# A change to a kernel

A Trainium2 kernel in raw Bass for eight cores. Each change is traced through the code before it is run; then its result is given, and at the end why.

## The inputs

From the reference program:

~~~python
D_MODEL = 1024
BATCH = 8
SEQ = 2048
DEPTH = 1
ATTN_WIDTH = 512
HEAD_DIM = 64
N_DIFF_HEADS = ATTN_WIDTH // (2 * HEAD_DIM)
CONV_WIDTH = 512
CONV_KERNEL = 31
N_BUCKETS = 32
MAX_DISTANCE = 128
Q_BLOCK = 128
LN_EPS = 1e-5
DEEPNORM_ALPHA = (2.0 * DEPTH) ** 0.25
DEEPNORM_BETA = (8.0 * DEPTH) ** -0.25
D_IN = 4 * ATTN_WIDTH + 3 * CONV_WIDTH + 2 * D_MODEL
SPLITS = (ATTN_WIDTH, 2 * ATTN_WIDTH, 3 * ATTN_WIDTH, 4 * ATTN_WIDTH,
          4 * ATTN_WIDTH + 2 * CONV_WIDTH, 4 * ATTN_WIDTH + 3 * CONV_WIDTH)
kernel_name = "hybrid_diffattn_conformer_gated_deepnorm"
def setup_inputs(seed: int = 0) -> dict:
    key = jax.random.key(seed)
    ks = jax.random.split(key, 16)
    f32 = jnp.float32
    x = jax.random.normal(ks[0], (BATCH, SEQ, D_MODEL), f32)
    w_in = jax.random.normal(ks[1], (DEPTH, D_MODEL, D_IN), f32) * D_MODEL ** -0.5
    col_scale = jnp.ones((D_IN,), f32).at[2 * ATTN_WIDTH:3 * ATTN_WIDTH].set(DEEPNORM_BETA)
    w_in = w_in * col_scale
    lambda_qk = jax.random.normal(ks[2], (DEPTH, 4, HEAD_DIM), f32) * 0.1
    subln_w = 1.0 + 0.02 * jax.random.normal(ks[3], (DEPTH, 2 * HEAD_DIM), f32)
    w_attn_proj = jax.random.normal(ks[4], (DEPTH, ATTN_WIDTH, D_MODEL), f32) * ATTN_WIDTH ** -0.5 * DEEPNORM_BETA
    conv_w = jax.random.normal(ks[5], (DEPTH, CONV_KERNEL, CONV_WIDTH), f32) * CONV_KERNEL ** -0.5
    conv_b = 0.02 * jax.random.normal(ks[6], (DEPTH, CONV_WIDTH), f32)
    conv_ln_g = 1.0 + 0.02 * jax.random.normal(ks[7], (DEPTH, CONV_WIDTH), f32)
    conv_ln_b = 0.02 * jax.random.normal(ks[8], (DEPTH, CONV_WIDTH), f32)
    w_conv_proj = jax.random.normal(ks[9], (DEPTH, CONV_WIDTH, D_MODEL), f32) * CONV_WIDTH ** -0.5 * DEEPNORM_BETA
    b_conv_proj = 0.02 * jax.random.normal(ks[10], (DEPTH, D_MODEL), f32)
    w_out = jax.random.normal(ks[11], (DEPTH, D_MODEL, D_MODEL), f32) * D_MODEL ** -0.5 * DEEPNORM_BETA
    post_ln_g = 1.0 + 0.02 * jax.random.normal(ks[12], (DEPTH, D_MODEL), f32)
    post_ln_b = 0.02 * jax.random.normal(ks[13], (DEPTH, D_MODEL), f32)
    rel_bias = 0.5 * jax.random.normal(ks[14], (N_BUCKETS, N_DIFF_HEADS), f32)
    return {"x": x, "w_in": w_in, "lambda_qk": lambda_qk, "subln_w": subln_w,
            "w_attn_proj": w_attn_proj, "conv_w": conv_w, "conv_b": conv_b,
            "conv_ln_g": conv_ln_g, "conv_ln_b": conv_ln_b, "w_conv_proj": w_conv_proj,
            "b_conv_proj": b_conv_proj, "w_out": w_out, "post_ln_g": post_ln_g,
            "post_ln_b": post_ln_b, "rel_bias": rel_bias}
~~~

## The kernel

This version passes the check below. Parts that the changes do not touch are left out, as marked.

~~~python
import math
from contextlib import ExitStack
import numpy as np
import concourse.bass as bass
import concourse.mybir as mybir
from concourse.ap import AP
from concourse.bass_utils import run_bass_kernel_spmd
F32 = mybir.dt.float32
BF16 = mybir.dt.bfloat16
AF = mybir.ActivationFunctionType
ALU = mybir.AluOpType
N_CORES = 8
SEQ = 2048
D_MODEL = 1024
CONV_K = 31
NQ = 8
LN_EPS = 1e-5
LAMBDA_INIT = 0.8 - 0.6 * math.exp(-0.3 * 0)
ALPHA = (2.0 * 1) ** 0.25
# ... lines 20 to 26 stand in the diff
        self.dma = dma
        self.deps = []
# ... lines 29 to 34 stand in the diff
        self.sig_val = 0
        self.prev_ring = None
class Sched:
    ENGS = ("pe", "act", "dve", "pool", "sp")
# ... lines 39 to 44 stand in the diff
        self.q = {e: [] for e in self.ENGS}
        self.last_write = {}
# ... lines 47 to 54 stand in the diff
            if lw is not None:
                deps.append(lw)
            deps.extend(self.readers.get(k, ()))
        for r in reads:
            lw = self.last_write.get(r)
            if lw is not None:
                deps.append(lw)
        for w in writes:
            lw = self.last_write.get(w)
            if lw is not None:
                deps.append(lw)
            deps.extend(self.readers.get(w, ()))
        for b in banks:
            lt = self.bank_last.get(b)
            if lt is not None:
                if lt.eng != eng:
                    deps.append(lt)
                op.order.append(lt)
        seen = set()
        for p in deps:
            if id(p) in seen or p is op:
                continue
            seen.add(id(p))
            op.order.append(p)
            if (not p.dma) and p.eng == eng and eng == "pe":
                continue
            p.signal = True
            op.deps.append(p)
        for r in reads:
            self.readers.setdefault(r, []).append(op)
        for w in writes:
            self.last_write[w] = op
            self.readers[w] = []
        for b in banks:
            self.bank_last[b] = op
        op.us = us if us is not None else self.DMA_US[eng] if dma else self.US[eng]
        op.pos = len(self.q[eng])
        op.fixed = self.fixed
        self.q[eng].append(op)
        return op
    def arrange(self):
        todo = {e: list(self.q[e]) for e in self.ENGS}
        done = {}
        free = {e: 0.0 for e in self.ENGS}
        lane = {"pool": 3.0, "sp": 3.0}
        out = {e: [] for e in self.ENGS}
        ready = {}
        def ready_at(op):
            t = ready.get(id(op))
            if t is None:
                t = 0.0
                for p in op.order:
                    x = done.get(id(p))
                    if x is None:
                        return None
                    if p.eng != op.eng or p.dma:
                        x += 0.13
                    if x > t:
                        t = x
# ... lines 114 to 119 stand in the diff
                cand = []
                for n, op in enumerate(todo[e][:self.AHEAD[e]]):
                    if n > 0 and op.fixed:
                        break
                    t = ready_at(op)
                    if t is not None:
                        cand.append((max(t, free[e]), op))
                choice[e] = None
                if cand:
                    first = min(c[0] for c in cand)
                    cand = [c for c in cand if c[0] <= first + 0.1]
                    choice[e] = cand[0]
            e = min((x for x in self.ENGS if choice[x] is not None), key=lambda x: choice[x][0])
            t, op = choice[e]
# ... lines 134 to 139 stand in the diff
                done[id(op)] = lane[e] + 0.7
            else:
                done[id(op)] = free[e] + (0.16 if e == "pe" else 0.05)
        self.q = out
    def emit(self):
        nc = self.nc
        with ExitStack() as es:
            sems = {}
            for e in ("pe", "act", "dve", "pool", "sp"):
                sems[("c", e)] = es.enter_context(nc.semaphore("c_" + e))
            for e in ("sp", "pool"):
                for i in range(self.RING):
                    sems[("d", e, i)] = es.enter_context(nc.semaphore("d_%s_%d" % (e, i)))
            for e in self.ENGS:
# ... lines 154 to 156 left out
                for op in self.q[e]:
                    if op.dma:
                        slot = nd % self.RING
                        op.sem_key = ("d", e, slot)
                        op.sig_val = 16 * (nd // self.RING + 1)
                        op.prev_ring = ring_last.get(slot)
                        ring_last[slot] = op
                        nd += 1
                    elif op.signal:
                        cnt += 1
                        op.sem_key = ("c", e)
                        op.sig_val = cnt
            block = es.enter_context(nc.Block())
            def run(ename):
                def body(eng):
                    waited = {}
                    for op in self.q[ename]:
                        need = {}
                        for p in op.deps:
                            if need.get(p.sem_key, 0) < p.sig_val:
                                need[p.sem_key] = p.sig_val
                        if op.dma and op.prev_ring is not None:
                            p = op.prev_ring
                            if need.get(p.sem_key, 0) < p.sig_val:
                                need[p.sem_key] = p.sig_val
                        for k, v in need.items():
                            if waited.get(k, 0) < v:
                                eng.wait_ge(sems[k], v)
                                waited[k] = v
                        ins = op.fn(eng)
                        if op.dma:
                            ins.then_inc(sems[op.sem_key], 16)
                        elif op.signal:
                            ins.then_inc(sems[op.sem_key], 1)
# ... lines 191 to 253 left out
def host_prep(inputs, T, D):
    KC = D // 128
# ... lines 256 to 290 left out
def build(T=SEQ, D=D_MODEL):
    KC = D // 128
    NTB = T // 128
    NTT = T // 512
    NH2 = D // 512
    SCALE = 64 ** -0.5
# ... lines 297 to 323 left out
    S = Sched(nc)
    A = Arena(nc, 16512, 229344)
    pdd = [nc.alloc_psum_tensor("pd%d" % i, [128, 1024], F32) for i in range(4)]
    ps = [pdd[k // 2][:, (k % 2) * 512:(k % 2) * 512 + 512] for k in range(8)]
    pd = [pdd[2], pdd[3]]
    psb = [p.bitcast(BF16) for p in ps]
    def B(i):
        return ("ps", i)
    xT = A.alloc("xT", [128, KC, T], BF16)
    oaT = A.alloc("oaT", [128, 4, T], BF16)
    upad = A.alloc("upad", [128, 4, T + 32], BF16)
    ucT = upad
# ... lines 336 to 347 left out
    hg = A.alloc("hg", [128, 4], F32)
    hb = A.alloc("hb", [128, 4], F32)
# ... lines 350 to 361 left out
    UW = 540
    NU4 = 2
    u4 = [A.alloc("u4", [128, 4, UW], BF16) for _ in range(NU4)]
    qT = [A.alloc("qT", [128, T], BF16) for _ in range(2)]
    kT = [A.alloc("kT", [128, T], BF16) for _ in range(2)]
    vaug = A.alloc("vaug", [128, NTB, 4, 130], BF16)
    ycf_off = A.p
    ycf = [A.alloc("ycf", [128, 4, 512], F32), A.alloc_at("ycf", [128, 4, 512], F32, wab_off)]
# ... lines 370 to 373 left out
    var_sb = A.alloc("var_sb", [128, 512], F32)
    rstd_c = A.alloc("rstd_c", [128, 512], F32)
    NTH = 4
    th = [A.alloc("th", [128, 512], F32) for _ in range(NTH)]
    NPT = 4
    pT2 = [A.alloc("pT", [128, 2, 512], BF16) for _ in range(NPT)]
    BT8 = A.alloc("BT8", [128, 4, 2, 128], BF16)
    epi_off = A.p
    NOB = 2
    osb = [A.alloc("osb", [128, 8, 130], F32) for _ in range(NOB)]
    rs = [A.alloc("rs", [128, 8], F32) for _ in range(NOB)]
# ... lines 385 to 389 left out
    NSGA = 4
# ... lines 391 to 404 left out
    def load_wh(h):
        s = h % 2
        S.add("pool", lambda e: e.dma_start(out=wh[s][:, :, :], in_=wh_d[h - 1]),
              writes=[("wh", s)] + [("whc", s, kk) for kk in range(4)], dma=4.9)
    def piece_wh(k):
        S.add("pool", lambda e: e.dma_start(out=wh[0][:, 2 * k:2 * k + 2, :], in_=wh0_d[k]), writes=[("whc", 0, k)], dma=1.25)
    def wh_keys(h):
        return [("wh", h % 2)] + [("whc", h % 2, k) for k in range(4)]
    def load_wab(m):
        S.add("pool", lambda e: e.dma_start(out=wab[m % 2][:, :, :], in_=wab_d[m]), writes=[("wab", m % 2)], dma=3.3)
    def load_xT(t):
        S.add("pool", lambda e: e.dma_start(out=xT[:, :, t * 512:(t + 1) * 512], in_=xt_d[t - 2]), writes=[("xT", t)], dma=6.6)
    def piece_xT(t, k):
        S.add("pool", lambda e: e.dma_start(out=xT[:, 2 * k:2 * k + 2, t * 512:(t + 1) * 512], in_=xt0_d[t][k]),
              writes=[("xTc", t, k)], dma=1.65)
    def xT_keys(t):
        return [("xT", t)] if t > 1 else [("xTc", t, k) for k in range(4)]
# ... lines 422 to 425 left out
    def piece_wv(k):
        S.add("pool", lambda e: e.dma_start(out=wv[:, 2 * k:2 * k + 2, :], in_=wv_d[k]), writes=[("wvc", k)], dma=1.65)
    for k in range(4):
        piece_xT(0, k)
        piece_wv(k)
# ... lines 431 to 442 stand in the diff
             (convw, convw_d, "convw"), (convb, convb_d, "convb"), (clng, clng_d, "clng"), (clnb, clnb_d, "clnb"),
             (bcp, bcp_d, "bcp")]
    for tt, src, key in small:
        if len(tt.shape) == 3:
            S.add("sp", (lambda tt=tt, src=src: lambda e: e.dma_start(out=tt[:, :, :], in_=src[:, :, :]))(), writes=[key], dma=3.0)
        else:
            S.add("sp", (lambda tt=tt, src=src: lambda e: e.dma_start(out=tt[:, :], in_=src))(), writes=[key], dma=3.0)
# ... lines 450 to 458 left out
    for i in range(NU4):
        S.add("dve", us=0.15, fn=lambda e, i=i: e.memset(u4[i][96:128, :, UW - 1:UW], 0.0), writes=[("u4z", i)])
    def setup():
        S.add("dve", us=0.15, fn=lambda e: e.memset(relb[32:33, :], 1.0), writes=["relb1"])
        for h in range(4):
            S.add("dve", us=0.2, fn=(lambda h=h: lambda e: e.tensor_copy(lhsg[h][:, :], relb[:, h:h + 1].to_broadcast([33, 128])))(),
                  reads=["relb", "relb1"], writes=[("lhsg", h)])
        S.add("dve", us=0.17, fn=lambda e: e.tensor_scalar(out=subw8[:, :], in0=subw8[:, :], scalar1=0.5 * (1.0 - LAMBDA_INIT), scalar2=None,
                                               op0=ALU.mult), reads=["subw8"], writes=["subw8"])
        S.add("dve", us=0.17, fn=lambda e: e.tensor_tensor(out=lamp[:, 0:64], in0=lamt[:, 0:64], in1=lamt[:, 64:128], op=ALU.mult),
              reads=["lamt"], writes=["lamp0"])
        S.add("dve", us=0.17, fn=lambda e: e.tensor_tensor(out=lamp[:, 64:128], in0=lamt[:, 128:192], in1=lamt[:, 192:256], op=ALU.mult),
              reads=["lamt"], writes=["lamp1"])
        S.add("dve", us=0.17, fn=lambda e: e.reduce_sum(out=lams[:, 0:1], in_=lamp[:, 0:64], axis=mybir.AxisListType.X),
              reads=["lamp0"], writes=["lams0"])
        S.add("dve", us=0.17, fn=lambda e: e.reduce_sum(out=lams[:, 1:2], in_=lamp[:, 64:128], axis=mybir.AxisListType.X),
              reads=["lamp1"], writes=["lams1"])
        S.add("act", us=0.17, fn=lambda e: e.activation(out=lams[:, 2:4], in_=lams[:, 0:2], func=AF.Exp), reads=["lams0", "lams1"],
              writes=["lams2"])
        S.add("dve", us=0.17, fn=lambda e: e.scalar_tensor_tensor(out=neglam[:, :], in0=lams[:, 3:4], scalar=-LAMBDA_INIT, in1=lams[:, 2:3],
                                                      op0=ALU.add, op1=ALU.subtract), reads=["lams2"], writes=["neglam"])
    def late_tables():
        S.add("dve", us=0.2, fn=lambda e: e.tensor_scalar(out=convw[:, :, :], in0=convw[:, :, :], scalar1=0.5, scalar2=None, op0=ALU.mult),
              reads=["convw"], writes=["convw"])
        S.add("dve", us=4.4, fn=lambda e: e.tensor_tensor(out=w4[:, :, :, :].rearrange("p g q c -> p (g q) c"),
                                               in0=eye32[:, :].unsqueeze(1).to_broadcast([128, 16 * NQ, 32]),
                                               in1=convw[:, :, :].rearrange("p g q -> p (g q)").unsqueeze(2).to_broadcast([128, 16 * NQ, 32]),
                                               op=ALU.mult),
              reads=[("eye32", q) for q in range(4)] + ["convw"], writes=["w4"])
        for dst, src, key, fac in ((hg, clng, "clng", 0.5), (hb, clnb, "clnb", 0.5), (qg, clng, "clng", 0.25), (qb, clnb, "clnb", 0.25)):
            S.add("dve", us=0.17, fn=lambda e, dst=dst, src=src, fac=fac: e.tensor_scalar(out=dst[:, :], in0=src[:, :], scalar1=fac, scalar2=None,
                                                                              op0=ALU.mult), reads=[key], writes=["clnf"])
    def do(f, *a):
        return lambda: f(*a)
# ... lines 493 to 496 left out
    def copy_on(eng, out, in_):
        if eng == "act":
            return lambda e: e.copy(out=out, in_=in_)
        return lambda e: e.tensor_copy(out, in_)
# ... lines 501 to 510 left out
    def qk_unit(which, h, t, bank, eng):
        mm_fm(wh[h % 2], 0 if which == "qT" else 128, t, bank, wh_keys(h))
        sink_qk(qT if which == "qT" else kT, which, h, t, bank, eng)
    pcount = [0]
    def rot_bank():
        pcount[0] += 1
        return 4 + (pcount[0] - 1) % 4
    def v_unit(n):
        bank = rot_bank()
        def mm(e):
            ins = None
            for c in range(KC):
                ins = e.matmul(ps[bank][:, :], xT[:, c, n * 128:(n + 1) * 128], wv[:, c, :], start=(c == 0), stop=(c == KC - 1))
            return ins
        S.add("pe", us=1.73, fn=mm, reads=wv_keys + xT_keys(n // 4), banks=[B(bank)])
        sink_v(n, bank)
    def sink_v(n, bank):
        eng = evac_engine()
# ... lines 529 to 531 left out
    def flush_bt8():
        while bt8_pending:
            bt8_pending.pop(0)()
    def g_step(h):
        gb = 2 + h % 2
        S.add("pe", us=0.95, fn=lambda e: e.matmul(ps[gb][:, 0:384], lhsg[h][:, :], ohs[:, :], start=True, stop=True),
              reads=[("lhsg", h), "ohs"], banks=[B(gb)])
        S.add("dve", us=0.17, fn=lambda e: e.tensor_copy(grep[h % 2][:, 383:384], ps[gb][:, 382:383]), writes=[("gfar", h % 2)], banks=[B(gb)])
        S.add("dve", lambda e: e.tensor_scalar(out=grep[h % 2][:, 0:383], in0=ps[gb][:, 0:383], scalar1=grep[h % 2][:, 383:384], scalar2=None,
                                               op0=ALU.subtract), reads=[("gfar", h % 2)], writes=[("grep", h % 2)], banks=[B(gb)])
        S.add("sp", lambda e: e.dma_start(out=gscr.ap()[h * 128:(h + 1) * 128, :], in_=grep[h % 2][:, :]),
              reads=[("grep", h % 2), ("gfar", h % 2)], writes=[("gscr", h)], dma=5.0)
        for dist in range(2):
            src = AP(gscr, h * 128 * 384 + dist * 128 + 127, [[383, 128], [1, 128]])
            S.add("sp", (lambda src=src, dist=dist: lambda e: e.dma_start(out=btf[2 * h + dist][:, :], in_=src))(), reads=[("gscr", h)],
                  writes=[("btf", 2 * h + dist)], dma=5.0)
            bt8_pending.append((lambda dist=dist: lambda: S.add(
                "dve", lambda e: e.tensor_scalar(out=BT8[:, h, dist, :], in0=btf[2 * h + dist][:, :], scalar1=8.0, scalar2=None, op0=ALU.mult),
                reads=[("btf", 2 * h + dist)], writes=[("BT8", h, dist)]))())
    thc = [0]
    th_busy = set()
    def next_th():
        for k in range(NTH):
            i = (thc[0] + k) % NTH
            if i not in th_busy:
                break
        assert i not in th_busy
        thc[0] = i + 1
# ... lines 560 to 571 stand in the diff
            S.add("dve", lambda e: e.scalar_tensor_tensor(out=sga[s][:, :], in0=th[i][:, :], scalar=1.0, in1=ps[bank][:, :],
                                                          op0=ALU.add, op1=ALU.mult),
                  reads=[("th", i)], writes=[("sga", s)], banks=[B(bank)])
        return i, fin
    def ga_unit(h, t):
        mm_fm(wh[h % 2], 256, t, FB, wh_keys(h))
        later(1, sink_ga(h, t, FB)[1])
    for t in range(2):
        tok = slice(t * 512, (t + 1) * 512)
        acc = [(4 + n, (lambda c, n=n: xT[:, c, t0 + n * 128:t0 + (n + 1) * 128]), (lambda c: wv[:, c, :]), "wvc") for n in range(4)
               for t0 in (t * 512,)]
        acc += [(1 + i, (lambda c, i=i: wh[0][:, c, i * 128:(i + 1) * 128]), (lambda c, tok=tok: xT[:, c, tok]), "whc") for i in range(3)]
        for k in range(4):
            for bank, left_, right, wk in acc:
                def mm0(e, k=k, bank=bank, left_=left_, right=right):
                    ins = None
                    for c in (2 * k, 2 * k + 1):
                        ins = e.matmul(ps[bank][:, :], left_(c), right(c), start=(c == 0), stop=(c == KC - 1))
                    return ins
                S.add("pe", us=0.43, fn=mm0, reads=[("xTc", t, k), ("wvc", k) if wk == "wvc" else ("whc", 0, k)], banks=[B(bank)])
        for n in range(4):
            sink_v(4 * t + n, 4 + n)
# ... lines 594 to 608 stand in the diff
    def later(k, f):
        late.append((cur_step[0] + k, f))
    def run_late(upto):
        while True:
            due = [x for x in late if x[0] <= upto]
            if not due:
                return
            x = min(due, key=lambda y: y[0])
            late.remove(x)
            x[1]()
    bth = {}
    def b_unit(m, t):
        i = next_th()
# ... lines 622 to 628 stand in the diff
        bank = rot_bank()
        mm_fm(wab[m % 2], 128, t, bank, [("wab", m % 2)])
        S.add("dve", lambda e: e.scalar_tensor_tensor(out=upad[:, m, 30 + t * 512:30 + (t + 1) * 512], in0=th[i][:, :], scalar=1.0,
                                                      in1=ps[bank][:, :], op0=ALU.add, op1=ALU.mult),
              reads=[("th", i)], writes=[("u", m, t), ("ut", m, t)], banks=[B(bank)])
    u4c = [0]
    u4slot = {}
    def load_u4(t, cc):
        sl = u4c[0] % NU4
        u4c[0] += 1
        u4slot[(t, cc)] = sl
        for gl in range(4):
            for sh in range(4):
                w = UW if sh < 3 else UW - 1
                S.add("sp", lambda e, gl=gl, sh=sh, w=w: e.dma_start(
                    out=u4[sl][32 * sh:32 * sh + 32, gl, 0:w],
# ... lines 645 to 651 stand in the diff
        def cv(e):
            ins = None
            for q in range(NQ):
                for gl in range(4):
                    ins = e.matmul(ps[FB][32 * gl:32 * gl + 32, :], w4[:, 4 * cc + gl, q, :],
                                   u4[sl][:, gl, 4 * q:4 * q + 512], start=(q == 0), stop=(q == NQ - 1))
            return ins
        S.add("pe", us=1.8, fn=cv, reads=["w4", ("u4z", sl), ("u4all", sl)], banks=[B(FB)])
        yb = ycf[t % 2]
        yk = ("ycf", t % 2, cc)
        def evict():
            S.add("dve", lambda e: e.tensor_scalar(out=yb[:, cc, :], in0=ps[FB][:, :], scalar1=convb[:, cc:cc + 1], scalar2=None, op0=ALU.add),
                  reads=["convb"], writes=[yk], banks=[B(FB)], after=table_keys + ab_keys if t < 2 else [])
        def casts():
            cast_done.add((t, cc))
            S.add("pool", us=0.65, fn=lambda e: e.tensor_copy(ybf[:, cc, :], yb[:, cc, :]), reads=[yk], writes=[("ybf", cc)], after=table_keys if t == 0 else [])
            S.add("act", lambda e: e.activation(out=ysq[:, cc, :], in_=yb[:, cc, :], func=AF.Square),
                  reads=[yk], writes=[("ysq", cc)], after=table_keys if t == 0 else [])
        later(1, evict)
        later(2, casts)
        nxt = conv_order.index((t, cc)) + NU4
        if nxt < len(conv_order):
            load_u4(*conv_order[nxt])
    cast_done = set()
    silu_done = set()
    def mean_unit(t):
        assert all((t, cc) in cast_done for cc in range(4))
        def stats(e):
            ins = None
            for cc in range(4):
                ins = e.matmul(ps[FB][:, :], onesdiv[:, :], ybf[:, cc, :], start=(cc == 0), stop=(cc == 3))
            return ins
        S.add("pe", us=0.87, fn=stats, reads=[("ybf", cc) for cc in range(4)] + ["onesdiv"], banks=[B(FB)])
        S.add("act", lambda e: e.copy(out=mean_sb[:, :], in_=ps[FB][:, :]), writes=["mean_sb"], banks=[B(FB)])
        def mean_sq():
            cast_done.add(("mean", t))
            S.add("dve", lambda e: e.tensor_tensor(out=var_sb[:, :], in0=mean_sb[:, :], in1=mean_sb[:, :], op=ALU.mult),
                  reads=["mean_sb"], writes=["var_sb"])
        later(1, mean_sq)
    def var_unit(t):
        yb = ycf[t % 2]
        def stats(e):
            ins = None
            for cc in range(4):
                ins = e.matmul(ps[FB][:, :], onesdiv[:, :], ysq[:, cc, :], start=(cc == 0), stop=(cc == 3))
            return ins
        S.add("pe", us=0.87, fn=stats, reads=[("ysq", cc) for cc in range(4)] + ["onesdiv"], banks=[B(FB)])
        def variance():
            assert ("mean", t) in cast_done
            S.add("dve", lambda e: e.scalar_tensor_tensor(out=var_sb[:, :], in0=ps[FB][:, :], scalar=LN_EPS, in1=var_sb[:, :],
# ... lines 702 to 708 stand in the diff
            S.add("dve", lambda e: e.tensor_tensor(out=yb[:, cc, :], in0=yb[:, cc, :], in1=mean_sb[:, :], op=ALU.subtract),
                  reads=["mean_sb"], writes=[("ycf", t % 2, cc)])
        def scale(cc):
            S.add("pool", lambda e: e.tensor_tensor(out=yb[:, cc, :], in0=yb[:, cc, :], in1=rstd_c[:, :], op=ALU.mult),
# ... lines 713 to 719 stand in the diff
        def affine(cc):
            S.add("dve", lambda e: e.tensor_scalar(out=yb[:, cc, :], in0=yb[:, cc, :], scalar1=qg[:, cc:cc + 1], scalar2=qb[:, cc:cc + 1],
                                                   op0=ALU.mult, op1=ALU.add), reads=["clnf"], writes=[("ycf", t % 2, cc)])
        def silu(cc, j):
            silu_done.add((t, cc))
# ... lines 725 to 732 stand in the diff
            later(1 + cc, do(centre, cc))
            later(3 + cc, do(scale, cc))
            later(4 + cc, do(act, cc))
    def gc_unit(t, cc, rot=False):
        i = next_th()
# ... lines 738 to 744 stand in the diff
            S.add("dve", lambda e: e.scalar_tensor_tensor(out=th[i][:, :], in0=th[i][:, :], scalar=1.0, in1=ps[bank][:, :],
                                                          op0=ALU.add, op1=ALU.mult),
                  reads=[("th", i)], writes=[("th", i)], banks=[B(bank)])
            S.add("pool", lambda e: e.tensor_tensor(out=u, in0=u, in1=th[i][:, :], op=ALU.mult),
                  reads=[("th", i)], writes=[("ucT", cc, t)])
        if rot:
# ... lines 751 to 757 left out
    def load_wg(m, after=()):
        S.add("pool", lambda e: e.dma_start(out=wg[m][:, :, :], in_=wg_d[m]), writes=[("wg", m)], dma=3.3, after=after)
    def load_wgc():
        S.add("pool", lambda e: e.dma_start(out=wv[:, :, :], in_=wgc_d[:, :, :]), writes=["wgc"], dma=6.6, after=wv_keys)
    def load_wap():
        S.add("pool", lambda e: e.dma_start(out=wap[:, :, :], in_=wap_d), writes=["wap"], dma=6.6,
              after=[("u4all", sl) for sl in range(NU4)] + [("u4z", sl) for sl in range(NU4)])
    def load_wcp():
        S.add("pool", lambda e: e.dma_start(out=wcp[:, :, :], in_=wcp_d), writes=["wcp"], dma=6.6, after=["w4"])
# ... lines 767 to 778 stand in the diff
    def gc_units(t, rot=False):
        return [do(gc_unit, t, cc, rot) for cc in range(4)]
    def ga_units(h):
        return [do(ga_unit, h, t) for t in torder if (h, t) not in sgac]
    def spread(a, b):
        out = []
        na, nb = len(a), len(b)
        i = j = 0
        while i < na or j < nb:
            if j >= nb or (i < na and i * nb <= j * na):
                out.append(a[i])
                i += 1
            else:
                out.append(b[j])
                j += 1
        return out
    def chain(*fs):
# ... lines 796 to 826 stand in the diff
    info = {}
    pending = []
    deferred_tr = []
    ACCB = [0, 1, 2]
    def acc_loc(c, rr):
        a = c * 4 + rr
        return ACCB[a // 3], (a % 3) * 130, (a % 3 == 0)
    def emit_scores(i):
# ... lines 835 to 837 left out
        ncol = 512 - c0
        sb = [4 + (i % 2) * 2, 5 + (i % 2) * 2]
        hs = h % 2
        def sc(e):
            ins = None
            for c in range(2):
                pr = slice(c * 64, (c + 1) * 64)
                ins = e.matmul(ps[sb[c]][:, 0:ncol], kT[hs][pr, j * 128:(j + 1) * 128],
                               qT[hs][pr, t * 512 + c0:(t + 1) * 512], start=True, stop=True)
            for c in range(2):
                for dist in range(2):
# ... lines 849 to 852 left out
                    ins = e.matmul(ps[sb[c]][:, off:off + 128], ident[:, :], BT8[:, h, dist, :], start=False, stop=True,
                                   skip_group_check=True)
            return ins
        n_near = 2 * sum(1 for dist in range(2) if 4 * t <= j + dist < 4 * t + 4)
        near = [("BT8", h, dist) for dist in range(2) if 4 * t <= j + dist < 4 * t + 4]
        S.add("pe", us=0.33 * ncol / 512 + 0.07 * n_near, fn=sc, reads=[("kT", hs, j // 4), ("qT", hs, t), "ident"] + near,
              banks=[B(sb[0]), B(sb[1])])
# ... lines 860 to 866 stand in the diff
        h, t, j = steps[i]
        r, c0, pi = info.pop(i)
        def pv(e, banks=ACCB):
            ins = None
            for c in range(2):
                for rr in range(r, 4):
                    bank, col, first = acc_loc(c, rr)
                    if bank not in banks:
                        continue
                    ins = e.matmul(ps[bank][:, col:col + 130], pT2[pi][:, c, rr * 128 - c0:(rr + 1) * 128 - c0],
                                   vaug[:, j, h, :], start=(j == 0 and first), stop=(j == 4 * t + rr), skip_group_check=True)
            return ins
        for banks in ([[b] for b in ACCB] if j == 0 else [ACCB]):
            S.add("pe", us=0.07 * (8 - 2 * r) / (3 if j == 0 else 1), fn=lambda e, banks=banks: pv(e, banks), reads=[("pT", pi), ("v", j), ("vones", j)], banks=[B(b) for b in banks])
        if j == 4 * t + 3:
            tile_epilogue(h, t)
    def tile_epilogue(h, t):
        ob = tcount[0] % NOB
        tb = tcount[0] % NOAB
        tcount[0] += 1
# ... lines 887 to 898 stand in the diff
        def bc(x):
            return x.unsqueeze(2).to_broadcast([128, 4, 128])
        def c_o1():
            S.add("dve", lambda e: e.tensor_tensor(out=od[ob][:, :, :], in0=osb_[:, 0:4, 0:128], in1=bc(rs[ob][:, 0:4]), op=ALU.mult),
                  reads=[("rs", ob)] + okeys, writes=[("od", ob)])
            S.add("pool", lambda e: e.tensor_tensor(out=osb_[:, 4:8, 0:128], in0=osb_[:, 4:8, 0:128], in1=bc(rs[ob][:, 4:8]), op=ALU.mult),
                  reads=[("rs", ob)] + okeys, writes=[("o2", ob)])
        def c_o2():
            S.add("dve", lambda e: e.tensor_tensor(out=od[ob][:, :, :], in0=od[ob][:, :, :], in1=osb_[:, 4:8, 0:128], op=ALU.add),
                  reads=[("o2", ob)], writes=[("od", ob)])
            S.add("pool", lambda e: e.tensor_tensor(out=osb_[:, 0:4, 0:128], in0=od[ob][:, :, :], in1=od[ob][:, :, :], op=ALU.mult),
                  reads=[("od", ob)], writes=[("o1", ob)])
        def c_ssq():
            S.add("dve", lambda e: e.reduce_sum(out=ssq[ob][:, :], in_=osb_[:, 0:4, 0:128], axis=mybir.AxisListType.X),
                  reads=[("o1", ob)], writes=[("ssq", ob)])
            S.add("dve", us=0.17, fn=lambda e: e.tensor_scalar(out=rstd[ob][:, :], in0=ssq[ob][:, :], scalar1=1.0 / 128.0, scalar2=LN_EPS,
                                                   op0=ALU.mult, op1=ALU.add),
                  reads=[("ssq", ob)], writes=[("rstd", ob)])
            S.add("pool", us=1.0, fn=lambda e: e.tensor_tensor(out=rstd[ob][:, :], in0=rstd[ob][:, :], in1=mhalf[:, 0:4], op=ALU.pow),
                  reads=[("rstd", ob), "mhalf"], writes=[("rstd", ob)])
        def c_f1():
            S.add("dve", lambda e: e.tensor_tensor(out=od[ob][:, :, :], in0=od[ob][:, :, :], in1=bc(rstd[ob][:, 0:4]), op=ALU.mult),
                  reads=[("rstd", ob)], writes=[("od", ob)])
        def c_f2():
            S.add("dve", lambda e: e.tensor_tensor(out=oab[tb][:, :, :], in0=od[ob][:, :, :],
                                                   in1=subw8[:, :].unsqueeze(1).to_broadcast([128, 4, 128]), op=ALU.mult),
                  reads=[("od", ob), "subw8"], writes=[("oab", tb)])
            deferred_tr.append((cur_step[0] + 2, c_tr))
        chunks.extend([c_o1, None, c_o2, None, c_ssq, None, c_f1, c_f2])
        def c_tr():
            def tro(e):
                ins = None
                for rr in range(4):
                    ins = e.transpose(psb[FB][:, rr * 128:(rr + 1) * 128], oab[tb][:, rr, :], ident[:, :])
# ... lines 933 to 939 stand in the diff
    def drain(k):
        while k > 0 and pending:
            ch = pending[0]
            f = ch.pop(0)
            if f is not None:
                f()
            k -= 1
            if not ch:
                pending.pop(0)
# ... lines 949 to 954 left out
    for i in range(len(steps) + LOOK):
        cur_step[0] = i
        if i < len(steps):
            h = steps[i][0]
            if i % per_head == 0:
                for g in range(h):
                    while groups[g]:
                        groups[g].pop(0)()
# ... lines 963 to 1008 left out
        return list(dict.fromkeys(k for a, b, keys in att if a < hi and lo < b for k in keys))
# ... lines 1010 to 1020 left out
    NSL = 6
# ... lines 1022 to 1039 left out
    unit = [0]
# ... lines 1041 to 1050 left out
    def merge_unit(m, ti, lo, hi):
        t = morder[ti]
        bk, sl = next_banks()
# ... lines 1054 to 1067 left out
        S.add("pe", mmC, reads=[("wg", m), "wap", "wcp"] + [("oaT", c, t) for c in range(4)] + [("ucT", c, t) for c in range(4)],
              banks=[B(b) for b in bk], us=5.2 * w / 512)
        for i, sg in ((0, sg1), (1, sg2)):
            S.add("act", lambda e, i=i, sg=sg: e.activation(out=sg[sl][:, 0:w], in_=ps[bk[i]][:, 0:w], func=AF.Sigmoid), writes=[("sg%d" % (i + 1), sl)],
                  banks=[B(bk[i])], after=over("sg%d" % (i + 1), sl) if m < 2 and ti == 0 else [], us=0.15 + 0.45 * w / 512)
# ... lines 1073 to 1078 left out
        S.add("pool", lambda e: e.tensor_tensor(out=mt[:, m, lo:hi], in0=sg1[sl][:, 0:w], in1=sg2[sl][:, 0:w], op=ALU.add),
              reads=[("sg1", sl), ("sg2", sl)], writes=[("mg", m, ti % 2, lo)],
              after=(over("mergedT", ti) if ti < 2 else []) + ([("mg", m, ti % 2, 0)] if lo > 0 else []), us=0.1 + 1.2 * w / 512)
        advance()
    def block_stages(k, b0):
        n = blocks[k]
        sl = k % NSL
        xs = k % NXR
        hk = [("hres", sl)]
        def resid():
            S.add("dve", lambda e: e.scalar_tensor_tensor(out=hres[sl][:, :], in0=xres[xs][:, :], scalar=ALPHA, in1=pdd[b0 // 2][:, :],
                                                          op0=ALU.mult, op1=ALU.add, accum_out=bst[sl][:, 0:1]), us=1.25,
                  reads=[("xres", xs)], writes=hk + [("bst0", sl)], banks=[B(b0), B(b0 + 1)],
                  after=over("hres", sl) + over("bst", sl) + over("nmr", sl) if k < NSL else [])
# ... lines 1093 to 1190 left out
    S.fixed = True
# ... lines 1192 to 1213 left out
~~~

## The check

Each version is built for the chip and then run in the instruction-level simulator with its race detector on. The run must end, and the outputs must be finite and agree with the reference within bounds. A version can fail by a data race, a semaphore race, a deadlock, NaN or inf, wrong values, a read of memory that it has not written, or a refusal by the build. The simulator fills memory that was never written with NaN and refuses most reads of bytes that still belong to an earlier tile. The race detector takes semaphore waits and drains, with what follows from them, as order. Queue order serves between TensorE's matmuls and transposes, except in the row-tile case below; on another engine it does not order a compute instruction's write after an earlier compute instruction's read, whatever the distance. It also counts as data races, when nothing orders them, two engines on one PSUM bank and 32-partition quadrant, reads included; two matmuls from different row tiles of one tiling mode into one bank and quadrant; and two Pool instructions in which different Q7 cores both read or both write the same 16 partitions, the cores being counted from each operand's start partition. A wait on an engine's compute instruction covers its earlier compute instructions. Most reads of SBUF or PSUM bytes last written under another tensor's name are refused, padding included.

## Change 1, to the kernel above

~~~diff
--- before.py
+++ after.py
@@ -20,7 +20,7 @@
 NEG = -30000.0
 _DBG = {}
 class _Op:
-    __slots__ = ("eng", "fn", "deps", "order", "us", "pos", "fixed", "dma", "signal", "sem_key", "sig_val", "prev_ring")
+    __slots__ = ("eng", "fn", "deps", "order", "us", "pos", "fixed", "tab", "dma", "signal", "sem_key", "sig_val", "prev_ring")
     def __init__(self, eng, fn, dma):
         self.eng = eng
         self.fn = fn
@@ -29,6 +29,7 @@
         self.order = []
         self.us = 0.0
         self.fixed = False
+        self.tab = None
         self.pos = 0
         self.signal = False
         self.sem_key = None
@@ -39,6 +40,7 @@
     RING = 24
     US = {"pe": 1.73, "act": 0.6, "dve": 0.69, "pool": 1.3, "sp": 0.1}
     DMA_US = {"pool": 0.75, "sp": 0.55}
+    TABLE_US = 1.28
     AHEAD = {"pe": 14, "act": 10, "dve": 16, "pool": 10, "sp": 1}
     def __init__(self, nc):
         self.nc = nc
@@ -47,8 +49,9 @@
         self.readers = {}
         self.bank_last = {}
         self.fixed = False
-    def add(self, eng, fn, reads=(), writes=(), banks=(), dma=False, after=(), us=None):
+    def add(self, eng, fn, reads=(), writes=(), banks=(), dma=False, after=(), us=None, tab=None):
         op = _Op(eng, fn, dma)
+        op.tab = tab
         deps = []
         for k in after:
             lw = self.last_write.get(k)
@@ -114,6 +117,7 @@
                 ready[id(op)] = t
             return t
         choice = {e: None for e in self.ENGS}
+        table = None
         stale = set(self.ENGS)
         while any(todo.values()):
             for e in self.ENGS:
@@ -134,6 +138,10 @@
             todo[e].remove(op)
             out[e].append(op)
             free[e] = t + op.us
+            if op.tab is not None:
+                if op.tab != table:
+                    free[e] += self.TABLE_US
+                table = op.tab
             if op.dma:
                 start = max(free[e] + 1.3, lane[e])
                 lane[e] = start + op.dma
@@ -431,12 +439,13 @@
         piece_wh(k)
     for k in range(4):
         piece_xT(1, k)
+    load_wab(0)
     load_xT(2)
-    load_wab(0)
     load_xT(3)
     load_wab(1)
+    load_wh(1)
     wv_keys = [("wvc", k) for k in range(4)]
-    S.add("sp", lambda e: e.nop(), reads=[("whc", 0, 3)])
+    S.add("sp", lambda e: e.nop(), reads=[("xT", 2)])
     S.add("sp", lambda e: e.dma_start(out=relb[0:32, :], in_=relb_d[:, :]), writes=["relb"], dma=3.0)
     S.add("sp", lambda e: e.dma_start(out=ohs[:, :], in_=oh_d[:, :]), writes=["ohs"], dma=3.0)
     small = [(subw8, subln_d.partition_broadcast(128), "subw8"), (lamt, lam_d.partition_broadcast(128), "lamt"),
@@ -560,12 +569,13 @@
         th_busy.add(i)
         return i
     sgac = {}
+    sga_free = list(range(NSGA))
     sga_done = set()
     def sink_ga(h, t, bank):
-        s = len(sgac) % NSGA
+        s = sga_free.pop(0)
         sgac[(h, t)] = s
         i = next_th()
-        S.add("act", lambda e: e.activation(out=th[i][:, :], in_=ps[bank][:, :], func=AF.Tanh, scale=0.5), writes=[("th", i)], banks=[B(bank)])
+        S.add("act", lambda e: e.activation(out=th[i][:, :], in_=ps[bank][:, :], func=AF.Tanh, scale=0.5), tab="tanh", writes=[("th", i)], banks=[B(bank)])
         def fin():
             sga_done.add((h, t))
             th_busy.discard(i)
@@ -594,15 +604,6 @@
         sink_qk(qT, "qT", 0, t, 1, "dve")
         sink_qk(kT, "kT", 0, t, 2, "act")
         sink_ga(0, t, 3)[1]()
-        if t == 1:
-            setup()
-    for t in range(2, NTT):
-        qk_unit("qT", 0, t, rot_bank(), "dve")
-        qk_unit("kT", 0, t, rot_bank(), "act")
-        for n in range(4 * t, 4 * t + 4):
-            v_unit(n)
-        g_step(2 * t - 4)
-        g_step(2 * t - 3)
     FB = 3
     cur_step = [0]
     late = []
@@ -622,7 +623,7 @@
         bth[(m, t)] = i
         bank = rot_bank()
         mm_fm(wab[m % 2], 0, t, bank, [("wab", m % 2)])
-        S.add("act", lambda e: e.activation(out=th[i][:, :], in_=ps[bank][:, :], func=AF.Tanh, scale=0.5), writes=[("th", i)], banks=[B(bank)])
+        S.add("act", lambda e: e.activation(out=th[i][:, :], in_=ps[bank][:, :], func=AF.Tanh, scale=0.5), tab="tanh", writes=[("th", i)], banks=[B(bank)])
     def a_unit(m, t):
         i = bth[(m, t)]
         th_busy.discard(i)
@@ -645,7 +646,8 @@
                     in_=upad[32 * gl:32 * gl + 32, cc, t * 512 + sh:t * 512 + sh + w]),
                     reads=["upad0", ("u", cc, t)] + ([("ut", cc, t - 1)] if t > 0 else []),
                     writes=[("u4", sl, gl, sh)], dma=0.5, after=[("u4all", sl)])
-        S.add("sp", lambda e: e.nop(), reads=[("u4", sl, gl, sh) for gl in range(4) for sh in range(4)], writes=[("u4all", sl)])
+        S.add("sp", lambda e: e.nop(), reads=[("u4", sl, gl, sh) for gl in range(4) for sh in range(4)],
+              writes=[("u4all", sl), ("u4done", t, cc)])
     conv_order = [(t, cc) for t in range(NTT) for cc in range(4)]
     def conv_unit(t, cc):
         sl = u4slot[(t, cc)]
@@ -702,7 +704,7 @@
                                                           op0=ALU.add, op1=ALU.subtract),
                   reads=["var_sb"], writes=["var_sb"], banks=[B(FB)])
         def root():
-            S.add("act", us=1.85, fn=lambda e: e.activation(out=var_sb[:, :], in_=var_sb[:, :], func=AF.Ln), reads=["var_sb"], writes=["var_sb"])
+            S.add("act", us=0.63, tab="ln", fn=lambda e: e.activation(out=var_sb[:, :], in_=var_sb[:, :], func=AF.Ln), reads=["var_sb"], writes=["var_sb"])
             S.add("act", us=0.6, fn=lambda e: e.activation(out=rstd_c[:, :], in_=var_sb[:, :], func=AF.Exp, scale=-0.5),
                   reads=["var_sb"], writes=["rstd_c"])
         def centre(cc):
@@ -713,7 +715,7 @@
                   reads=["rstd_c"], writes=[("ycf", t % 2, cc)])
         def act(cc):
             j = next_th()
-            S.add("act", us=0.75, fn=lambda e: e.activation(out=th[j][:, :], in_=yb[:, cc, :], func=AF.Tanh, scale=hg[:, cc:cc + 1], bias=hb[:, cc:cc + 1]),
+            S.add("act", us=0.82, tab="tanh", fn=lambda e: e.activation(out=th[j][:, :], in_=yb[:, cc, :], func=AF.Tanh, scale=hg[:, cc:cc + 1], bias=hb[:, cc:cc + 1]),
                   reads=[("ycf", t % 2, cc), "clnf"], writes=[("th", j)])
             later(1, lambda: affine(cc))
             later(2, lambda: silu(cc, j))
@@ -725,8 +727,7 @@
             th_busy.discard(j)
             S.add("dve", lambda e: e.scalar_tensor_tensor(out=ucT[:, cc, t * 512:(t + 1) * 512], in0=th[j][:, :], scalar=1.0, in1=yb[:, cc, :],
                                                           op0=ALU.add, op1=ALU.mult),
-                  reads=[("th", j), ("ycf", t % 2, cc)], writes=[("ucT", cc, t)],
-                  after=[("u", cc, t)] + ([("ut", cc, t - 1)] if t > 0 else []))
+                  reads=[("th", j), ("ycf", t % 2, cc), ("u4done", t, cc)], writes=[("ucT", cc, t)])
         later(1, variance)
         later(2, root)
         for cc in range(4):
@@ -738,7 +739,7 @@
         u = ucT[:, cc, t * 512:(t + 1) * 512]
         bank = rot_bank() if rot else FB
         mm_fm(wv, cc * 128, t, bank, ["wgc"])
-        S.add("act", lambda e: e.activation(out=th[i][:, :], in_=ps[bank][:, :], func=AF.Tanh, scale=0.5), writes=[("th", i)], banks=[B(bank)])
+        S.add("act", lambda e: e.activation(out=th[i][:, :], in_=ps[bank][:, :], func=AF.Tanh, scale=0.5), tab="tanh", writes=[("th", i)], banks=[B(bank)])
         def fin():
             assert (t, cc) in silu_done
             th_busy.discard(i)
@@ -767,12 +768,14 @@
     torder = (3, 0, 2, 1)
     morder = (0, 2, 3, 1)
     LOOK = 2
-    def qk_units(h):
-        out = [do(qk_unit, "qT", h, torder[0], FB, "dve")]
+    def qk_units(h, rot=False):
+        def unit(which, t, eng):
+            qk_unit(which, h, t, rot_bank() if rot else FB, eng)
+        out = [do(unit, "qT", torder[0], "dve")]
         for t in range(NTT):
-            out.append(do(qk_unit, "kT", h, t, FB, "act"))
+            out.append(do(unit, "kT", t, "act"))
         for t in torder[1:]:
-            out.append(do(qk_unit, "qT", h, t, FB, "dve"))
+            out.append(do(unit, "qT", t, "dve"))
         return out
     def conv_units(t):
         return [do(conv_unit, t, cc) for cc in range(4)] + [do(mean_unit, t), do(var_unit, t)]
@@ -796,31 +799,43 @@
         return lambda: [f() for f in fs]
     def tail_of(units, f):
         return units[:-1] + [chain(units[-1], f)]
-    for m in range(4):
+    def glu(m, t):
+        b_unit(m, t)
+        a_unit(m, t)
+    for t in range(2):
+        glu(0, t)
+    for t in range(2, NTT):
+        qk_unit("qT", 0, t, rot_bank(), "dve")
+        qk_unit("kT", 0, t, rot_bank(), "act")
+        for n in range(4 * t, 4 * t + 4):
+            v_unit(n)
+        glu(0, t)
+    load_wab(2)
+    load_wgc()
+    load_u4(0, 0)
+    setup()
+    for t in range(NTT):
+        glu(1, t)
+        g_step(t)
+    load_wab(3)
+    load_u4(0, 1)
+    for m in range(2, 4):
         for t in range(NTT):
-            b_unit(m, t)
-            a_unit(m, t)
-            if m == 0 and t == 1:
-                flush_bt8()
-            if m == 1 and t == 0:
-                load_wab(2)
-            if m == 2 and t == 0:
-                load_wab(3)
-                load_wgc()
-                load_wh(1)
-        if m == 0:
-            late_tables()
-        if m < NU4:
-            load_u4(0, m)
+            glu(m, t)
+            if m == 2 and t == 1:
+                late_tables()
+        if m == 2:
+            flush_bt8()
     wh_all = [("wh", 0), ("wh", 1)]
+    convs = [conv_units(t) for t in range(NTT)]
     groups = [
-        spread(conv_units(0), spread(tail_of(ga_units(0), do(load_wh, 2)), qk_units(1))),
-        spread(conv_units(1), spread(tail_of(ga_units(1), do(load_wh, 3)), qk_units(2))),
-        spread(conv_units(2), spread(ga_units(2), qk_units(3))),
-        spread(tail_of(conv_units(3), chain(load_wcp, load_wap)), spread(ga_units(3), gc_units(0))) +
-        tail_of(gc_units(1), chain(*[do(load_wg, m, wh_all) for m in range(3)])),
+        spread(convs[0], spread(tail_of(ga_units(0), do(load_wh, 2)), qk_units(1))),
+        spread(convs[1], spread(tail_of(ga_units(1), do(load_wh, 3)), qk_units(2))),
+        spread(convs[2], spread(ga_units(2), qk_units(3))),
+        spread(tail_of(convs[3], chain(load_wcp, load_wap)), spread(ga_units(3), gc_units(0))) +
+        tail_of(gc_units(2), chain(*[do(load_wg, m, wh_all) for m in range(3)])),
     ]
-    rest = gc_units(2, True) + gc_units(3, True)
+    rest = gc_units(3, True) + gc_units(1, True)
     steps = [(h, t, j) for h in range(4) for t in torder for j in range(4 * t + 4)]
     ptc = [0]
     tcount = [0]
@@ -860,7 +875,7 @@
         pi = ptc[0] % NPT
         ptc[0] += 1
         pdv = pd[i % 2][:, :].rearrange("p (c n) -> p c n", c=2)
-        S.add("act", us=0.12 + 2 * ncol / 1200, fn=lambda e: e.activation(out=pT2[pi][:, :, 0:ncol], in_=pdv[:, :, 0:ncol], func=AF.Exp, scale=SCALE),
+        S.add("act", us=0.2 + 2 * ncol / 1230, fn=lambda e: e.activation(out=pT2[pi][:, :, 0:ncol], in_=pdv[:, :, 0:ncol], func=AF.Exp, scale=SCALE),
               writes=[("pT", pi)], banks=[B(sb[0]), B(sb[1])])
         info[i] = (r, c0, pi)
     def emit_pv(i):
@@ -887,12 +902,12 @@
         osb_ = osb[ob]
         for bi, bank in enumerate(ACCB):
             na = 3 if bi < 2 else 2
-            S.add("act", us=0.43, fn=copy_on("act", osb_[:, 3 * bi:3 * bi + na, :], ps[bank][:, 0:na * 130].rearrange("p (a e) -> p a e", a=na)),
+            S.add("act", us=0.5, fn=copy_on("act", osb_[:, 3 * bi:3 * bi + na, :], ps[bank][:, 0:na * 130].rearrange("p (a e) -> p a e", a=na)),
                   writes=[("o", ob, bi)], banks=[B(bank)], after=[("o1", ob), ("o2", ob)])
         okeys = [("o", ob, bi) for bi in range(3)]
         chunks = [None]
         def c_rs():
-            S.add("dve", us=0.17, fn=lambda e: e.reciprocal(out=rs[ob][:, 0:8], in_=osb_[:, :, 128]), reads=okeys, writes=[("rs", ob)])
+            S.add("dve", us=0.2, fn=lambda e: e.reciprocal(out=rs[ob][:, 0:8], in_=osb_[:, :, 128]), reads=okeys, writes=[("rs", ob)])
             S.add("dve", us=0.17, fn=lambda e: e.tensor_scalar(out=rs[ob][:, 4:8], in0=rs[ob][:, 4:8], scalar1=neglam[:, 0:1], scalar2=None,
                                                    op0=ALU.mult), reads=[("rs", ob), "neglam"], writes=[("rs", ob)])
         chunks.append(c_rs)
@@ -933,7 +948,8 @@
                 return ins
             S.add("pe", us=0.26, fn=tro, reads=[("oab", tb), "ident"], banks=[B(FB)])
             s = sgac[(h, t)]
-            assert (h, t) in sga_done and all(sgac[x] != s or x == (h, t) for x in list(sgac)[list(sgac).index((h, t)):])
+            assert (h, t) in sga_done
+            sga_free.append(s)
             S.add("dve", lambda e: e.tensor_tensor(out=oaT[:, h, t * 512:(t + 1) * 512], in0=psb[FB][:, 0:512], in1=sga[s][:, :], op=ALU.mult),
                   reads=[("sga", s)], writes=[("oaT", h, t)], banks=[B(FB)])
         pending.append(chunks)
~~~

### Trace

**Step 1. The hunks in order.**
1. `_Op` gains the slot `tab`, set to None. `TABLE_US` and the `tab` argument of `add` are new.
2. `arrange` keeps `table` and adds 1.28 to `free[e]` when the tab changes. Only the modelled order moves.
3. Pool loads: `load_wab(0)` goes ahead of `load_xT(2)`, `load_wh(1)` goes early, and the SP nop reads `("xT", 2)`.
4. `sga` slots come from the list `sga_free`. `tab="tanh"` is added on several activations.
5. `setup()`, the t=2,3 projections and the `g_step` calls leave the startup loops and return further down.
6. The nop of `load_u4` also writes `("u4done", t, cc)`.
7. `root`, `act` and the scores Exp get new `us` or `tab` values. `silu` swaps its `after` for a read of `u4done`.
8. `qk_units` gets a `rot` flag.
9. The front loops are rebuilt with `glu`. `load_wab(2)`, `load_wgc`, `load_u4(0,0)`, `late_tables` and `flush_bt8` move.
10. Group 3 now ends with `gc_units(2)`, and `rest` is gc 3 then gc 1.
11. `c_tr` appends its slot to `sga_free` in place of part of an assertion.

**Step 2. Can the new cost model break order or cause a deadlock?** `arrange` picks only an op whose `ready_at` is not None, so every member of `op.order` is already placed. The emitted queues therefore embed in one topological order. Ring waits name an earlier DMA on the same queue. `op.tab` is written in `add` and initialised in `__init__`, and `__slots__` names it. The charge changes only times. Lines 191 to 253 are left out, but nothing in them is touched.

**Step 3. Does `silu` still wait for every reader of the bytes it overwrites?** `ucT = upad`. Silu(t,cc) writes columns 512t to 512t+512. Load (t,cc) reads from 512t, and its last column is below 512t+542. Load (t-1,cc) reads up to 512t+30, so both overlap the write.

For t=1: load (1,cc) covers 512..1053 and load (0,cc) covers 0..541. The write covers 512..1023. Load (2,cc) starts at 1024, so it is clear of the write.

The nop of load (1,cc) has `reads=[("u4", sl, gl, sh) ...]`, so SP waits for all 16 DMAs before it. The full count means the data has landed. The nop of (0,cc) stands earlier on SP, since `AHEAD["sp"]` is 1 and `conv_order` goes t=0 first, and it waited for its own DMAs in the same way. Silu waits on `c_sp` for the later nop, which covers the earlier one.

The earlier DVE writes by `a_unit` are ordered too, because loads read `("u", cc, t)` and `("ut", cc, t-1)` first. At t=3, the load ends at 1536+542=2078, inside T+32=2080.

Is the key written before silu is added? `load_u4(t,cc)` is added before `conv_unit(t,cc)`, which looks up `u4slot[(t, cc)]`, and silu follows `var_unit(t)`. The read therefore finds a writer.

**Step 4. Can `sga_free.pop(0)` meet an empty list, or hand out a live slot?** Startup takes slot 0 for (0,0) and slot 1 for (0,1). `ga_units(0)` is then (0,3) and (0,2), taking slots 2 and 3. All four are live.

The first scores tile is t=3, steps 0..15. Its `c_tr` comes near step 28 and frees slot 2. Tile t=0 ends at step 19 and tile 2 at step 31. `ga_units(1)` starts in group 1, at step 40 or soon after, when slots 2 and another have returned.

The passing code assigned slots modulo 4 and asserted at each `c_tr` that no later tile already held the slot. So under its pacing at most four were live at a time. The unit counts of the groups are the same, so the free list holds at least one slot at each pop. The pacing lines 963 to 1008 are left out.

The append precedes the DVE read in program text, but both are in one `c_tr` call. A later `fin` writes `("sga", s)` and so depends on that reader. No overwrite is open.

**Step 5. Are the reloaded weights free of readers still to come?** `load_wab(2)` writes `("wab", 0)`. The readers are `glu(0,0..3)`, all added before it. `load_wab(3)` follows `glu(1,0..3)`. `glu(2,*)` reads slot 0 after load 2, and `glu(3,*)` reads slot 1 after load 3.

`load_wgc` has `after=wv_keys`. The v_units 8..15 are added in the t=2,3 loop above it, and startup used `("wvc", k)`. All readers are on record, and none comes later except gc, which reads `"wgc"`.

`load_wh(1)` writes `("wh", 1)` early. Head 1 first reads it in group 0. The allocation of `wh` is left out; the load carried no `after` before either, so no overlay on it is visible.

**Step 6. Tables.** `setup()` is added before `g_step(0)`, so `("lhsg", h)` has a writer. In the loop `g_step(t)` runs for t=0..3 on banks 2,3,2,3. `glu` uses banks 4..7, and the previous users of 2 and 3 are in `bank_last`. `grep[h % 2]` for h=2 waits on the h=0 DMA through the readers of `gfar` and `grep`.

`flush_bt8` runs after m=2, with eight closures, and scores are added later, so `("BT8", h, dist)` exists. `late_tables` at m=2, t=1 writes `w4` and `clnf` before any `conv_unit`. Could a buffer laid over the tables be written too early? `evict` and `casts` carry `after=table_keys`, resolved at add time, after all these ops. The contents of `table_keys` are left out.

**Step 7. First `u4` loads.** `load_u4(0,0)` follows `glu(0,0)`, and `load_u4(0,1)` follows `glu(1,*)`. Slots 0 and 1 are distinct, and the next load is (0,2) from `conv_unit(0,0)`. On SP, `load_u4(0,0)` precedes the gscr DMAs and waits only for `a_unit(0,0)`, which needs no SP table. There is no cycle.

**Step 8. `th` in the front.** `glu` takes one slot and discards it in `a_unit`, so one is busy at a time. Startup's `fin` is immediate. There is no assertion to trip.

**Step 9. The gc order.** `fin` asserts `(t, cc) in silu_done`. For gc 2, conv 2 belongs to group 2, which is flushed before head 3. For gc 3, first in `rest`, conv 3's last silu comes about nine steps after `var_unit(3)`. Four gc 2 units and the loop's end lie between them. The handover to `rest` is left out, so this margin rests on unseen pacing.

`morder` is (0,2,3,1). Gc 0 and 2 are in group 3, then 3, then 1, which matches the merges. The old `rest` needed gc 2 before the second merge. The new one needs gc 3 by the third and gc 1 by the fourth, a looser demand.

**Step 10. Names.** `unit` inside `qk_units` is local, so the later `unit = [0]` is unaffected. Its arguments match `do(unit, "kT", t, "act")`. `glu` and the loads are defined before use. No operand changes engine, dtype or memory, and no space is added.

**Step 11. Weighing.** No printed line gives a fault. The riskiest new access is the `silu` write over `upad`, closed by the nop's `writes=[("u4all", sl), ("u4done", t, cc)]` together with SP's in-order queue. What remains is the unseen pacing behind the gc 3 assertion and the hidden overlays. The forecast is a pass.

Verdict before the run: it passes the check (chance of passing: 87 in 100).

### Result

The version passed the check.

## Why change 1 passed

A near version read memory that it had not written, or went out of bounds:

~~~text
RuntimeError: Attempt to read data for sbuf tensor lhsg_78_120 (id: 83) accessed memory that's uninitialized
~~~

From that version to this one:

~~~diff
--- before.py
+++ after.py
@@ -814,4 +814,5 @@
     load_wgc()
     load_u4(0, 0)
+    setup()
     for t in range(NTT):
         glu(1, t)
@@ -819,27 +820,21 @@
     load_wab(3)
     load_u4(0, 1)
-    setup()
-    for i, u in enumerate(qk_units(1, True)):
-        u()
-        if i == 3:
-            late_tables()
     for m in range(2, 4):
         for t in range(NTT):
             glu(m, t)
+            if m == 2 and t == 1:
+                late_tables()
         if m == 2:
             flush_bt8()
     wh_all = [("wh", 0), ("wh", 1)]
     convs = [conv_units(t) for t in range(NTT)]
-    g0 = tail_of(ga_units(0), do(load_wh, 2))
-    h1 = spread(tail_of(ga_units(1), do(load_wh, 3)), qk_units(2))
-    g3, c3 = ga_units(3), convs[2][2:] + convs[3]
     groups = [
-        g0[:1] + convs[0][:4] + g0[1:] + convs[0][4:] + convs[1][:4],
-        h1[:2] + convs[1][4:5] + h1[2:4] + convs[1][5:] + h1[4:],
-        spread(convs[2][:2], spread(ga_units(2), qk_units(3))),
-        g3[:1] + c3[:2] + g3[1:2] + c3[2:4] + g3[2:3] + c3[4:8] + tail_of(g3[3:], chain(*[do(load_wg, m, wh_all) for m in range(3)])) +
-        tail_of(c3[8:], chain(load_wcp, load_wap)),
+        spread(convs[0], spread(tail_of(ga_units(0), do(load_wh, 2)), qk_units(1))),
+        spread(convs[1], spread(tail_of(ga_units(1), do(load_wh, 3)), qk_units(2))),
+        spread(convs[2], spread(ga_units(2), qk_units(3))),
+        spread(tail_of(convs[3], chain(load_wcp, load_wap)), spread(ga_units(3), gc_units(0))) +
+        tail_of(gc_units(2), chain(*[do(load_wg, m, wh_all) for m in range(3)])),
     ]
-    rest = [u for t in morder for u in gc_units(t, True)]
+    rest = gc_units(3, True) + gc_units(1, True)
     steps = [(h, t, j) for h in range(4) for t in torder for j in range(4 * t + 4)]
     ptc = [0]
~~~

The easiest place to break was the moved setup of the bias tables. `g_step(h)` issues a PE matmul with `reads=[("lhsg", h), "ohs"]`, and the copies into `lhsg[h]` are made only in `setup()`.

`Sched.add` turns a read into a wait only through `lw = self.last_write.get(r)`. A key with no writer yet gives no dependency and no error. Program text must therefore add the writer first. This rule comes from the code.

Here `setup()` stands before `for t in range(NTT): glu(1, t); g_step(t)`, so each of the four matmuls waits for the DVE copy of its own head.

The near version had `setup()` after that loop and after `load_u4(0, 1)`. Its four `g_step` matmuls had no edge to the copies. The message names the `lhsg` tensor as uninitialized, which fits: likely the first such matmul read it, though the message names no instruction. In the kernel before the change, `if t == 1: setup()` stood ahead of every `g_step`, which protected the same read.

The other moved orders also hold: `load_wab(2)` follows all of `glu(0, t)`, `late_tables()` precedes every `conv_unit`, and `("u4done", t, cc)` is written by the nop that waits for all 16 loads.

On a chip. No chip run of this version is shown, and a pass in the simulator leaves that open.

The trace in hindsight. The forecast was right. Step 6 decided it: `setup()` is added before `g_step(0)`, "so `("lhsg", h)` has a writer". Step 11 ranked the `silu` write as the riskiest access instead; its closing in step 3 recounts correctly (512..1053, 0..541, end 2078 of 2080).

Step 7 is false in "waits only for `a_unit(0,0)`": the loads also read `"upad0"`, whose writer is in left-out lines.

Step 4 (pacing of `sga_free`), step 5 (where `wh` lies), step 6 (`table_keys`) and step 9 (the margin before gc 3) rested on left-out lines. The pass settles these for the simulator: no empty pop, no tripped assertion and no overlay fault.

To carry over. When a setup block or its consumers move in a kernel whose scheduler derives waits from the last recorded writer, check for each read key that its writer is added earlier in program text, because a missing writer yields no wait and no error.
